# A change to a kernel

A Trainium2 kernel in raw Bass. Each change is traced through the code before it is run; then its result is given, and at the end why.

## The inputs

From the reference program:

~~~python
D_MODEL = 1024
BATCH = 1
SEQ = 128
DEPTH = 2
DEC_BATCH = 1
DEC_SEQ = 512
PAST_LEN = 128
GRID_W = 64
POS_BASE = 10000.0
N_EVEN = (DEPTH + 1) // 2
N_ODD = DEPTH // 2
N_DIR = 2
A_HEADS = 12
A_HEAD_DIM = 64
D_A = A_HEADS * A_HEAD_DIM
DECAY_LORA = 64
AAA_LORA = 64
GATE_LORA = 128
B_GROUPS = 4
B_GROUP_DIM = 64
D_B = B_GROUPS * B_GROUP_DIM
D_C = 512
CONV_WIDTH = 31
D_HEADS = 4
D_HEAD_DIM = 128
D_D = D_HEADS * D_HEAD_DIM
CHUNK = 128
N_EXPERTS = 16
D_EXPERT = 1024
EC_FACTOR = 2
RMS_EPS = 1e-6
LN_EPS = 1e-5
GN_EPS = 64e-5
kernel_name = 'hybrid_rwkv7_fnet_conformer_gmlp_ec_moe_diffusion_step'
~~~

The reference program's inputs, by name, type and shape:

~~~text
x_prompt: float32 [1, 128, 1024]
x_sample: float32 [1, 512, 1024]
state_wkv: float32 [1, 1, 2, 12, 64, 64]
c: float32 [1, 1024]
c_ctx: float32 [1024]
mod_w: float32 [2, 1024, 6144]
mod_b: float32 [2, 6144]
norm_mix: float32 [2, 1024]
norm_ffn: float32 [2, 1024]
final_norm: float32 [1024]
ev_w_in: float32 [1, 1024, 2560]
ev_w_out: float32 [1, 1024, 1024]
ev_mu_rkv: float32 [1, 3, 768]
ev_mu_wag: float32 [1, 3, 1024]
ev_w0: float32 [1, 2, 768]
ev_w1: float32 [1, 2, 1024, 64]
ev_w2: float32 [1, 2, 64, 768]
ev_a0: float32 [1, 2, 768]
ev_a1: float32 [1, 2, 1024, 64]
ev_a2: float32 [1, 2, 64, 768]
ev_g1: float32 [1, 1024, 128]
ev_g2: float32 [1, 128, 768]
ev_k_k: float32 [1, 768]
ev_k_a: float32 [1, 768]
ev_r_k: float32 [1, 12, 64]
ev_gn_w: float32 [1, 768]
ev_gn_b: float32 [1, 768]
od_w_in: float32 [1, 1024, 2048]
od_w_out: float32 [1, 1024, 1024]
od_conv_w: float32 [1, 31, 512]
od_conv_b: float32 [1, 512]
od_cln_g: float32 [1, 512]
od_cln_b: float32 [1, 512]
od_vln_g: float32 [1, 512]
od_vln_b: float32 [1, 512]
od_w_s: float32 [1, 4, 128, 128]
od_b_s: float32 [1, 4, 128]
moe_router: float32 [2, 1024, 16]
moe_router_b: float32 [2, 16]
moe_w_gate: float32 [2, 16, 1024, 1024]
moe_w_up: float32 [2, 16, 1024, 1024]
moe_w_down: float32 [2, 16, 1024, 1024]
~~~

## The kernel

This version passes the check below. Parts that the changes do not touch are left out, as marked.

~~~python
from contextlib import ExitStack, contextmanager
import numpy as np
import concourse.bass as bass
from concourse import mybir
ALU = mybir.AluOpType
ACT = mybir.ActivationFunctionType
AX = mybir.AxisListType
F32 = mybir.dt.float32
F32R = mybir.dt.float32r
U8 = mybir.dt.uint8
U32 = mybir.dt.uint32
P = 128
# ... lines 13 to 15 left out
T = NS + NP
# ... lines 17 to 19 left out
HP = 6
# ... lines 21 to 49 left out
def build(nc, t):
    ctx = ExitStack()
    with ctx:
        def sb(name, shape, dt=F32):
            return ctx.enter_context(nc.sbuf_tensor(name, shape, dt))
        lasting, passing = {}, {}
        scope = []
        def sem(name):
            if name.startswith(("slab", "act_done", "dve_done", "pool_done", "sp_done", "pe_done", "swdma")):
                if name not in lasting:
                    lasting[name] = ctx.enter_context(nc.semaphore(name))
                return lasting[name]
            if name not in passing:
                passing[name] = scope[-1].enter_context(nc.semaphore(name))
            return passing[name]
# ... lines 65 to 85 left out
        ps = ctx.enter_context(nc.psum_tensor("ps", [P, 8, 512], F32))
        psf = ps[:, :, :].rearrange("p b n -> p (b n)")
        def pair(q):
            return psf[:, q * 1024:q * 1024 + T]
# ... lines 90 to 109 left out
        def routing_scratch():
            flat = work["lora"][:, :, :].rearrange("p s n -> p (s n)")
# ... lines 112 to 117 left out
        def fold_router(dve, l):
            wr, br, parts, shifted = routing_scratch()
            wg, mean = routing_weights()
# ... lines 121 to 124 left out
            for r in range(2):
                dve.tensor_tensor(wg[:, :, r, 0:E], wr, bcast(gain[:, 2 * l + 1, :, r], 2, E), ALU.mult).then_inc(dve_done, 1)
# ... lines 127 to 131 left out
            pe.matmul(ps[:, 7, 256:256 + 2 * E], ones[:, :], routing_scratch()[3].rearrange("p r e -> p (r e)"), start=True, stop=True).then_inc(sem("bias_summed"), 1)
# ... lines 133 to 135 left out
            dve.wait_ge(sem("bias_summed"), 1).then_inc(sem("bias_summed"), -1)
# ... lines 137 to 151 left out
        def sum_and_route_first(pe):
            wg, mean = routing_weights()
# ... lines 154 to 159 left out
            for r, a, b in SEGS:
                for i in range(4):
                    route_add(pe, i, wg[:, i, r], x[:, i], (a, b), stop=i == 3 and r == 1)
        def sum_and_route_next(pe):
            wg, mean = routing_weights()
# ... lines 165 to 168 left out
            for r, a, b in SEGS:
                for i in range(3):
                    route_add(pe, i, wg[:, 4 + i, r], x[:, 4 + i], (a, b), stop=(i, r) not in ((0, 0), (1, 1), (2, 1)))
        def sum_and_route_last(pe):
            wg, mean = routing_weights()
            pe.wait_ge(sem("xsq_ready"), 1).then_inc(sem("xsq_ready"), -1)
            route_add(pe, 0, wg[:, 7, 0], x[:, 7], (0, NS), stop=True)
            route_add(pe, 3, mean, h[:, 3], (0, NS), stop=True)
            route_add(pe, 1, wg[:, 7, 1], x[:, 7], (NS, T), stop=True)
# ... lines 178 to 183 left out
        def copy_sums(act, q=3):
            act.wait_ge(sem("xsums_ready"), 1).then_inc(sem("xsums_ready"), -1)
            act.activation(h[:, 4], pair(q), ACT.Copy).then_inc(sem("xsums_copied"), 1)
# ... lines 187 to 191 left out
        def keep_busy(pe, bank, n):
            for _ in range(n):
                pe.matmul(ps[:, bank, 0:P], ident, ident, start=True, stop=True)
# ... lines 195 to 217 left out
        act_done, dve_done, pool_done, sp_done = (sem(e + "_done") for e in ("act", "dve", "pool", "sp"))
        @contextmanager
        def mixer_memory(layer):
            with ExitStack() as mem:
                mix = mem.enter_context(nc.sbuf_tensor(f"mix_{layer}", [P, KC, T], F32))
                lora = mem.enter_context(nc.sbuf_tensor(f"lora_{layer}", [P, 3, T], F32))
# ... lines 224 to 226 left out
                area = mem.enter_context(nc.sbuf_tensor(f"wk_{layer}", [P, size], F32))
                work.update(area=area, size=size, mix=mix, lora=lora, tables=tables, m8=m8)
# ... lines 229 to 237 left out
        def expert_memory(layer):
            with ExitStack() as mem:
                def tile(name, shape, dt=F32):
                    work[name] = mem.enter_context(nc.sbuf_tensor(f"{name}_{layer}", shape, dt))
# ... lines 242 to 284 left out
        def norm(l, n, prefetch=None):
            with stage() as block:
# ... lines 287 to 293 left out
                def _(pe):
                    keep_busy(pe, 0, 5)
# ... lines 296 to 352 left out
        def mod_turn(pe, parts, bank=6):
# ... lines 354 to 358 left out
        def copy_rows(act):
            act.wait_ge(sem("rows_ready"), 1).then_inc(sem("rows_ready"), -1)
            act.activation(mod_rows(), psf[:, 6 * 512:8 * 512], ACT.Copy).then_inc(sem("rows_copied"), 1)
        def take_mods(dve, a, b, bank=6):
# ... lines 363 to 376 left out
        def opening():
            mix, lora = work["mix"], work["lora"]
# ... lines 379 to 388 left out
            xm = (lora, cv(3, T))
# ... lines 390 to 396 left out
            with stage() as block:
# ... lines 398 to 511 left out
                def _(act):
# ... lines 513 to 530 left out
                    for m in range(2):
                        act.activation(ufeat[:, m], pair(1 + m), ACT.Copy).then_inc(act_done, 1)
                    act.wait_ge(act_done, 2).then_inc(act_done, -2)
                    act.sem_inc(sem("u_sbuf"), 1)
                    for tt in range(NT):
                        act.wait_ge(sem("utok_ready"), 1).then_inc(sem("utok_ready"), -1)
                        act.activation(utok[:, tt].rearrange("p m k n -> p (m k n)"), ps[:, tt % 2], ACT.Copy).then_inc(sem("utok_copied"), 1)
                    for m in range(2):
                        act.wait_ge(sem("fourier_ready"), 1).then_inc(sem("fourier_ready"), -1)
                        act.activation(mix[:, HP + m], pair(1 + m), ACT.Copy).then_inc(sem("fourier_read"), 1)
                    for s in range(3):
                        act.wait_ge(sem("lora_ready"), 1).then_inc(sem("lora_ready"), -1)
                        act.activation(lora[:, s], pair(s), ACT.Copy if s == 1 else ACT.Tanh, scale=(1.0, 1.0, 0.5)[s]).then_inc(act_done, 1)
                        done(*(("half_sigmoid",) if s == 2 else ()))
                @block.vector
                def _(dve):
                    def done(n=1):
                        dve.wait_ge(dve_done, n).then_inc(dve_done, -n)
                    def prompt(c):
                        dve.wait_ge(sem("scaled_d"), 1).then_inc(sem("scaled_d"), -1)
                        dve.tensor_scalar(h[:, c, NS:T], h[:, c, NS:T], gain[:, 0, c, 1:2], mod[:, 0, 0, c, 1:2], ALU.mult, ALU.add).then_inc(dve_done, 1)
                        done()
                        dve.sem_inc(sem("h_prompt"), 1)
                    def mixed(c):
                        d, hc = dh[:, c % 2], h[:, c]
                        dve.wait_ge(sem("h_mixed"), 1).then_inc(sem("h_mixed"), -1)
                        dve.tensor_tensor(d[:, 1:T - 1], hc[:, 0:T - 2], hc[:, 2:T], ALU.add).then_inc(dve_done, 1)
                        done()
                        dve.tensor_copy(d[:, 0:NS + 1:NS], hc[:, 1:NS + 2:NS]).then_inc(dve_done, 1)
                        dve.tensor_copy(d[:, NS - 1:T:NP], hc[:, NS - 2:T - 1:NP]).then_inc(dve_done, 1)
                        done(2)
                        dve.scalar_tensor_tensor(d, d, 0.5, hc, ALU.mult, ALU.subtract).then_inc(dve_done, 1)
                        done()
                        if c >= 2:
                            dve.wait_ge(sem("xm_used"), 1).then_inc(sem("xm_used"), -1)
                        mu = V("mu_wag").rearrange("p (s c) -> p s c", s=3)
                        for s in range(3):
                            dve.scalar_tensor_tensor(xm[c % 2][:, s], d, mu[:, s, c:c + 1], hc, ALU.mult, ALU.add).then_inc(sem("xm_ready"), 1)
                    dve.memset(mod_wide(), 0.0).then_inc(dve_done, 1)
                    done()
                    dve.wait_ge(sem("th"), 1).then_inc(sem("th"), -1)
                    cond = V("cond").rearrange("p (c r) -> p c r", r=2)
                    dve.scalar_tensor_tensor(th, th, 1.0, cond, ALU.add, ALU.mult).then_inc(dve_done, 1)
                    done()
                    dve.tensor_scalar(mod_wide()[:, :, 30:32], th, 0.5, None, ALU.mult).then_inc(dve_done, 1)
                    done()
                    dve.sem_inc(sem("scond"), 1)
                    token_rates(dve)
                    take_mods(dve, 0, EARLY)
                    take_gain(dve, 0, 0)
                    dve.wait_ge(sem("spread"), 1).then_inc(sem("spread"), -1)
                    for c in range(KC):
                        dve.tensor_tensor(h[:, c, 0:NS], x[:, c, 0:NS], pair(0)[:, 0:NS], ALU.mult).then_inc(sem("scaled"), 1)
                        dve.tensor_tensor(h[:, c, NS:T], x[:, c, NS:T], pair(0)[:, NS:T], ALU.mult).then_inc(sem("scaled_d"), 1)
                        if c:
                            prompt(c - 1)
                    prompt(KC - 1)
                    for c in range(KC):
                        mixed(c)
                    dve.wait_ge(sem("half_sigmoid"), 1).then_inc(sem("half_sigmoid"), -1)
                    dve.tensor_scalar(lora[:, 2], lora[:, 2], 0.5, 0.5, ALU.mult, ALU.add).then_inc(dve_done, 1)
                    done()
        def out_weights():
            late = Carve()(3, KC, 256)
# ... lines 595 to 601 stand in the diff
                mm = pe.matmul(pair(OUT_AT[m])[:, a:b], out_weights()[m // 2][:, c, m % 2 * P:(m % 2 + 1) * P], mix[:, (c + 1) % HP if c < HP else c, a:b], start=first, stop=last)
            return mm
        EARLY_OUT = [c for c in range(KC) if c != HP - 1]
        def even_heads():
            mix, lora, wk = work["mix"], work["lora"], work["area"]
            ca = Carve()
            mat = ca(NT, 2, 2, 4, P)
            xx = ca(NT, 2, 2, 2, HD)
            yw = ca(NT, 2, 2, HD)
            us = Carve(ca.at - NT * 4 * HD)(2, NT, P)
            assert ca.at == PAIR0[0]
            win = ca(KC, 3, P)
            w2 = ca(2, P)
            wg = ca(P)
            hpv = ca(NHPV)
            hv = ca(NHPV + 13)
            warm = ca(1)
            gnv = ca(2)
            ar = ca(2, NT, 2, P)
            nb = ca(2, NT, P)
            kp = ca(2, NT, P)
            tokm = ca(NT, 4, P)
            vtok = ca(NT, P)
            s0 = ca(2, NT, P)
            rs = ca(4, P)
            bon = ca(T)
            lw0 = ca(T)
            rel = ca(2, NT, P + 1)
            eP = ca(2, NT, P + 1)
            eN = rel
            ec = ca(2, NT)
            ctr = ca(NT)
            stin = ca(2, HD)
            sout = ca(2, HD)
            stmp = ca(2, P)
            ecc = ca(2, NT)
            proj, shf, rkv, kk = x[:, 0:2], x[:, 2:4], x[:, 4:7], x[:, 7]
            lw = (lw0, kk)
            icl = (proj[:, 0], shf[:, 0])
            ysb, yc, ysq, root, gate = proj[:, 1], proj[:, 0], lw0, rkv[:, 1], shf[:, 1]
            place = (1, 0, 0)
            HALF_MU, HALF_W0, HALF_A0, HALF_KA, ONE_MU, ONE_KA = 12, 15, 17, 20, 21, 24
            headones = C("headones")
            eye64 = C("eye64")
            tri = C("tri").rearrange("p (z n) -> p z n", z=2)
            lv = work["m8"]
            invT = lambda g, z, hh, lo, hi: xx[lo:hi, g, z, 0, hh]
# ... lines 649 to 668 left out
            with stage() as block:
                @block.sync
                def _(sp):
# ... lines 672 to 680 left out
                    def load_gate(i):
                        sp.dma_start(wg, w2v[bass.ds(i, 1), :, 2].rearrange("a p n -> p (a n)")).then_inc(sem("wg_in"), 16)
# ... lines 683 to 717 left out
                def _(pe):
# ... lines 719 to 727 left out
                    def low_ranks(s, places):
                        for a, b in halves:
                            for z, q in enumerate(places):
                                last = pe.matmul(pair(q)[:, a:b], w2[z * HD:z * HD + HD, s], lora[z * HD:z * HD + HD, s, a:b], start=True, stop=True)
                                if b == T:
                                    last.then_inc(sem("e_ready"), 1)
                    def low_rank(s, z, q):
                        for a, b in halves:
                            last = pe.matmul(pair(q)[:, a:b], w2[z * HD:z * HD + HD, s], lora[z * HD:z * HD + HD, s, a:b], start=True, stop=True)
# ... lines 737 to 777 left out
                    def heads(following):
                        def turned(tt):
                            if tt == 0:
                                pe.wait_ge(sem("gate_read"), 1).then_inc(sem("gate_read"), -1)
# ... lines 782 to 874 left out
                        if following:
# ... lines 876 to 887 left out
                        with pe.Fori(0, LEVELS - 2) as lev:
# ... lines 889 to 898 left out
                            take("x_new", 2)
                            take("yw_copied", 1)
                            correct(3)
                            middle(1)
                            take("x_new", 2)
                            take("yw_copied", 1)
                            correct(4)
                            take("yw_copied", 1)
                            middle(2)
                            if following:
                                keys(lev)
                        take("x_new", 4)
                        correct(0, False)
                        take("yw_copied", 1)
                        middle(3)
                        correct(1, False)
                        take("yw_copied", 1)
                        middle(4)
                        take("x_new", 2)
                        correct(2, False)
                        corner_middle(0)
                        take("x_new", 2)
                        take("yw_copied", 1)
                        correct(3, False)
                        corner_middle(1)
                        take("x_new", 2)
                        take("yw_copied", 1)
                        correct(4, False)
                        take("yw_copied", 1)
                        corner_middle(2)
                        take("x_new", 2)
                        take("yw_copied", 1)
                        corner_middle(3)
                        corner(0)
                        corner(1)
                        take("x_new", 2)
                        take("yw_copied", 1)
                        corner_middle(4)
                        corner(2)
                        take("yw_copied", 1)
                        corner(3)
                        take("yw_copied", 1)
                        corner(4)
                        if following:
                            slot_read()
                            low_ranks(0, (2, 1))
                        else:
# ... lines 946 to 951 stand in the diff
                                if following:
                                    ahead(3 * j)
                                pe.wait_ge(sem("r_copied"), 1).then_inc(sem("r_copied"), -1)
                            for q, (z, tt) in enumerate(cells):
                                for hh in range(2):
                                    lo, hi = hh * HD, hh * HD + HD
                                    last = pe.matmul(ps[:, 7, q * P + lo:q * P + hi], mat[:, tt, z, hh, 0], rs[:, q, lo:hi], start=True, stop=True)
                            last.then_inc(sem("u_ready"), 1)
# ... lines 960 to 966 stand in the diff
                            if j == 1:
                                pe.wait_ge(sem("s_read"), 1).then_inc(sem("s_read"), -1)
                            for q, (z, tt) in enumerate(cells):
                                pe.matmul(ps[:, 4, q * P:(q + 1) * P], tokm[:, tt, 2 + z], vtok[:, tt], start=True, stop=False)
# ... lines 971 to 977 stand in the diff
                            for z in range(2):
                                last = pe.matmul(pair(3)[:, tt * P:(tt + 1) * P], s0[:, z, tt], ar[:, z, tt, 1], start=z == 0, stop=False)
                            if following and tt + 1 in QUERY_ENDS[1:]:
                                last.then_inc(sem("ar_read"), 1)
                            for z in range(2):
                                for hh, (lo, hi) in enumerate(HALF):
                                    pe.matmul(pair(3)[lo:hi, tt * P:(tt + 1) * P], us[:, z, tt, lo:hi], mat[:, tt, z, hh, 1], start=False, stop=False)
                            if tt == 0:
                                pe.wait_ge(sem("mat_joined"), 1).then_inc(sem("mat_joined"), -1)
                            for hh, (lo, hi) in enumerate(HALF):
                                last = pe.matmul(pair(3)[lo:hi, tt * P:(tt + 1) * P], vtok[:, tt, lo:hi], mat[:, tt, 0, hh, 3], start=False, stop=True)
                        last.then_inc(sem("y_ready"), 1)
                        if following:
# ... lines 991 to 997 stand in the diff
                            last = pe.matmul(pair(2)[:, a:b], headones, ysb[:, a:b], start=True, stop=True)
# ... lines 999 to 1007 stand in the diff
                    def slabs(a, b):
                        for n in range(a, b):
                            mod_slab(pe, n)
                    pe.wait_ge(sem("slab4"), 64).then_inc(sem("slab4"), -64)
                    project(K, 0, range(KC))
                    low_ranks(0, (1, 2))
                    slabs(18, 19)
                    slot_read(2)
                    low_ranks(1, (0, 1))
                    slabs(19, 20)
                    slot_read()
                    knorm(2)
                    slot_read()
                    project(Q, 0, range(KC))
                    slabs(20, 21)
                    slot_read()
                    project(VV, 1, range(KC))
                    slabs(21, 2 * PARTS)
                    slot_read(3)
                    mod_turn(pe, PARTS - EARLY, 5)
                    for i in range(HP - 1):
                        heads(True)
                    heads(False)
                @block.scalar
                def _(act):
                    def done(*names):
                        act.wait_ge(act_done, 1).then_inc(act_done, -1)
                        for name in names:
                            act.sem_inc(sem(name), 1)
                    def copy_raw(s, q, *names, parts=None):
                        if parts:
                            act.wait_ge(sem("keys_ready"), parts).then_inc(sem("keys_ready"), -parts)
                        else:
                            act.wait_ge(sem("e_ready"), 1).then_inc(sem("e_ready"), -1)
                        if s == VV:
                            act.wait_ge(sem("icl_used"), 1).then_inc(sem("icl_used"), -1)
                        act.activation(proj[:, place[s]], pair(q), ACT.Copy).then_inc(act_done, 1)
                        done("raw_ready", "e_read", *names)
                    def scale_raw(s):
                        act.activation(rkv[:, s], proj[:, place[s]], ACT.Identity, scale=hv[:, ONE_MU + s:ONE_MU + s + 1]).then_inc(act_done, 1)
                        done("raw_scaled")
                    def decay_tanh(z, lw=lw, q=None):
                        act.wait_ge(sem("e_ready"), 1).then_inc(sem("e_ready"), -1)
                        act.activation(lw[z], pair(1 - z if q is None else q), ACT.Tanh, scale=0.5, bias=hv[:, HALF_W0 + z:HALF_W0 + z + 1]).then_inc(act_done, 1)
                        done("e_read", "lw_ready")
                    def icl_tanh(z, q, *names):
                        act.wait_ge(sem("e_ready"), 1).then_inc(sem("e_ready"), -1)
                        if z == 0:
                            act.wait_ge(sem("k_shifted"), 1).then_inc(sem("k_shifted"), -1)
                        act.activation(icl[z], pair(q), ACT.Tanh, scale=0.5, bias=hv[:, HALF_A0 + z:HALF_A0 + z + 1]).then_inc(act_done, 1)
                        done("e_read", "icl_ready", *names)
                    def rel_done():
                        act.wait_ge(sem("rel_ready"), 1).then_inc(sem("rel_ready"), -1)
                    def exps(z):
                        act.activation(eP[:, z], rel[:, z], ACT.Exp, scale=-EXPH / 2).then_inc(act_done, 1)
                        act.activation(eN[:, z], rel[:, z], ACT.Exp, scale=EXPH / 2).then_inc(act_done, 1)
                        act.wait_ge(act_done, 1).then_inc(act_done, -1)
                        done("exp_ready")
                    def k_squares():
                        act.wait_ge(sem("k_ready"), 1).then_inc(sem("k_ready"), -1)
                        act.activation(kk, rkv[:, K], ACT.Square, scale=hv[:, HPV["k_k"]:HPV["k_k"] + 1]).then_inc(act_done, 1)
                        done("sq_ready")
                    def k_root(q):
                        act.wait_ge(sem("e_ready"), 1).then_inc(sem("e_ready"), -1)
                        act.activation(kk, pair(q), ACT.Sqrt).then_inc(act_done, 1)
                        done("e_read", "knorm_root")
                    def copy_r(j, bank):
                        act.wait_ge(sem("r_ready"), 1).then_inc(sem("r_ready"), -1)
# ... lines 1076 to 1084 stand in the diff
                        act.activation(shf[:, 0], pair(1), ACT.Copy).then_inc(act_done, 1)
                        done("bonus_read", "bonus_copied")
                    def y_root():
                        act.wait_ge(sem("yvar_ready"), 1).then_inc(sem("yvar_ready"), -1)
                        act.activation(root, pair(1), ACT.Sqrt, scale=1.0 / HD, bias=eps[:, 2:3]).then_inc(act_done, 1)
                        done("yroot_ready")
                    def heads(following):
                        for tt in range(NT):
                            act.wait_ge(sem("tok_ready"), 1).then_inc(sem("tok_ready"), -1)
                            act.activation(tokm[:, tt].rearrange("p u n -> p (u n)"), ps[:, tt % 2], ACT.Copy).then_inc(act_done, 1)
                            done("tok_copied")
                            if tt == 3:
                                act.wait_ge(sem("vtok_ready"), 1).then_inc(sem("vtok_ready"), -1)
                                act.activation(vtok.rearrange("p t n -> p (t n)"), pair(1), ACT.Copy).then_inc(act_done, 1)
                                done("vtok_copied")
                        y_root()
                        act.sem_inc(sem("yvar_read"), 1)
                        copy_r(0, 1)
                        for u in range(NZ):
                            g, w = u % NT, 4 * HD if u < NZ - NT else 2 * HD
                            act.wait_ge(sem("yw_ready"), 1).then_inc(sem("yw_ready"), -1)
                            act.activation(yw[:, g].rearrange("p z h n -> p (z h n)")[:, 0:w], (middle_at(g) if u < NZ - NT else ps[:, mbank(g), 0:w]), ACT.Copy).then_inc(sem("yw_copied"), 1)
                            if following and u == NT + 2:
                                act.activation(warm, eps[:, 0:1], ACT.Tanh).then_inc(act_done, 1)
                                done()
                            if u == NZ - NT + 1:
                                act.wait_ge(sem("tail_done"), 1).then_inc(sem("tail_done"), -1)
                                if following:
                                    copy_raw(K, 0, parts=NT)
                        for first, end, bank in CORNERS:
                            n = end - first
                            act.wait_ge(sem("corner_ready"), 1).then_inc(sem("corner_ready"), -1)
                            act.activation(mat[0:HD, first:end, 0, :, 0, HD:P], ps[0:HD, bank, 0:n * P].rearrange("p (t h n) -> p t h n", t=n, h=2), ACT.Copy).then_inc(act_done, 1)
                            act.activation(mat[HD:P, first:end, 1, :, 0, 0:HD], ps[HD:P, bank, 0:n * P].rearrange("p (t h n) -> p t h n", t=n, h=2), ACT.Copy).then_inc(act_done, 1)
                            act.wait_ge(act_done, 1).then_inc(act_done, -1)
                            done("corner_copied")
                        if following:
                            act.wait_ge(sem("hv_act"), 1).then_inc(sem("hv_act"), -1)
                            scale_raw(K)
                            decay_tanh(0, q=2)
                        for j, cells in enumerate(steps):
                            if j:
                                copy_r(j, 6)
                            if following and j == ST - 1:
                                act.sem_inc(sem("states_read"), 1)
                            if following and j == 1:
                                rel_done()
                                exps(0)
                                rel_done()
                                k_squares()
                            if following and j == 2:
                                scale_raw(Q)
                            act.wait_ge(sem("u_ready"), 1).then_inc(sem("u_ready"), -1)
                            act.activation(cells_of(usf, j), ps[:, 7, 0:2 * P].rearrange("p (u n) -> p u n", u=2), ACT.Copy).then_inc(act_done, 1)
                            if j == 0:
                                act.activation(us[:, :, ST], ps[:, 7, 2 * P:4 * P].rearrange("p (u n) -> p u n", u=2), ACT.Copy).then_inc(act_done, 1)
                                act.wait_ge(act_done, 1).then_inc(act_done, -1)
                            done("u_copied")
                            if following:
                                if j == 0:
                                    decay_tanh(1, q=1)
                                    icl_tanh(0, 0)
                                    icl_tanh(1, 1)
                                if j == 1:
                                    exps(1)
                                    k_root(1)
                                    copy_raw(Q, 0)
                                if j == ST - 1:
                                    copy_raw(VV, 0, "win_free")
                                    scale_raw(VV)
                        if following:
                            act.wait_ge(sem("r_shifted"), 1).then_inc(sem("r_shifted"), -1)
                        act.wait_ge(sem("y_ready"), 1).then_inc(sem("y_ready"), -1)
# ... lines 1158 to 1167 stand in the diff
                        if not following:
                            y_root()
                    copy_raw(K, 0)
                    act.wait_ge(sem("hv_act"), 1).then_inc(sem("hv_act"), -1)
                    scale_raw(K)
                    decay_tanh(0, q=1)
                    decay_tanh(1, (lw0, bon), 2)
                    icl_tanh(0, 0)
                    icl_tanh(1, 1)
                    k_squares()
                    rel_done()
                    exps(0)
                    k_root(2)
                    rel_done()
                    exps(1)
                    copy_raw(Q, 0)
                    scale_raw(Q)
                    copy_raw(VV, 1, "win_free")
                    scale_raw(VV)
                    copy_rows(act)
                    act.wait_ge(sem("r_shifted"), 1).then_inc(sem("r_shifted"), -1)
                    act.wait_ge(sem("ahead_done"), 1).then_inc(sem("ahead_done"), -1)
                    act.sem_inc(sem("gate_read"), 1)
                    act.sem_inc(sem("gate_copied"), 1)
                    copy_bonus()
                    act.activation(ysq, rkv[:, VV], ACT.Square).then_inc(act_done, 1)
                    done("ysq_ready")
                    for i in range(HP - 1):
                        heads(True)
                    heads(False)
                @block.gpsimd
                def _(pool):
                    pool.memset(s0, 0.0).then_inc(pool_done, 1)
                    pool.memset(gnv, 0.0).then_inc(pool_done, 1)
                    pool.wait_ge(pool_done, 2).then_inc(pool_done, -2)
                    pool.sem_inc(sem("s0_zero"), 1)
                    with pool.Fori(0, HP) as i:
                        for s in (K, Q, VV):
                            src, out = proj[:, place[s]], shf[:, place[s]]
                            pool.wait_ge(sem("raw_ready"), 1).then_inc(sem("raw_ready"), -1)
                            pool.tensor_tensor(out[:, 1:T - 1], src[:, 0:T - 2], src[:, 2:T], ALU.add).then_inc(pool_done, 1)
                            pool.wait_ge(pool_done, 1).then_inc(pool_done, -1)
                            pool.tensor_copy(out[:, 0:NS + 1:NS], src[:, 1:NS + 2:NS]).then_inc(pool_done, 1)
                            pool.tensor_copy(out[:, NS - 1:T:NP], src[:, NS - 2:T - 1:NP]).then_inc(pool_done, 1)
                            pool.wait_ge(pool_done, 2).then_inc(pool_done, -2)
                            pool.sem_inc(sem("shf_ready"), 1)
                        pool.wait_ge(sem("invT_free"), 2).then_inc(sem("invT_free"), -2)
                        pool.tensor_copy(xx.rearrange("p g z k h n -> p (g z k h) n"), bcast(eye64, 1, NT * 8)).then_inc(pool_done, 1)
# ... lines 1216 to 1222 left out
                def _(dve):
# ... lines 1224 to 1295 left out
                    def key_queries(following):
                        if following:
# ... lines 1298 to 1301 left out
                    def queries(k, following):
                        a, b = QUERY_ENDS[k], QUERY_ENDS[k + 1]
                        if following:
# ... lines 1305 to 1309 left out
                        if k == len(QUERY_ENDS) - 2:
                            dve.sem_inc(sem("invT_free"), 2 if following else 1)
# ... lines 1312 to 1329 left out
                    def y_gated(slot):
                        dve.wait_ge(sem("gate_copied"), 1).then_inc(sem("gate_copied"), -1)
                        dve.tensor_tensor(mix[:, slot].rearrange("p a n -> p (a n)"), yc, gate, ALU.mult).then_inc(dve_done, 1)
# ... lines 1333 to 1361 left out
                    def heads(i, following):
# ... lines 1363 to 1372 left out
                        for q in range(NZ):
# ... lines 1374 to 1383 left out
                            if g == NT - 1:
                                for k in TAIL[lev]:
                                    tail(k, i)
                                if following and lev == LEVELS - 2:
# ... lines 1388 to 1411 left out
                        if following:
# ... lines 1413 to 1415 left out
                        if following:
# ... lines 1417 to 1420 left out
                        if following:
                            normed_k()
                        advance(2)
                        if following:
# ... lines 1425 to 1434 left out
                        if not following:
                            for k in range(4):
                                y_rate(k)
                            y_scaled()
                            y_shifted()
                            y_gated(slice(0, 1))
                    dve.wait_ge(sem("s0_zero"), 1).then_inc(sem("s0_zero"), -1)
                    vectors()
                    shift(K)
                    decay(0)
                    decay(1, (lw0, bon))
                    key_features(0)
                    key_features(1)
                    normed_k()
                    norm_features(0)
                    norm_features(1)
                    shift(Q)
                    key_queries(False)
                    for k in range(2):
                        queries(k, False)
                    shift(VV)
                    bonus_input()
                    dve.sem_inc(sem("ahead_done"), 1)
                    take_mods(dve, EARLY, PARTS, 5)
                    dve.sem_inc(sem("ymean_read"), 1)
                    for l, n in ((0, 1), (1, 0), (1, 1)):
                        take_gain(dve, l, n)
                    for i in range(HP - 1):
                        heads(i, True)
                    heads(HP - 1, False)
        def out_proj(l):
            with stage() as block:
                @block.sync
                def _(sp):
                    load_router(sp, l)
                    sp.dma_start(x[:, :, :], t["xsave"].rearrange("(c p) n -> p c n", p=P)).then_inc(sem("x_back"), 16)
                    load_raw(sp, l, 0, 0)
                    sp.wait_ge(sem("first_out_used"), 1).then_inc(sem("first_out_used"), -1)
                    for n in range(1, RAW):
                        load_raw(sp, l, 0, n)
                @block.tensor
                def _(pe):
                    for m in range(KC):
                        if m < 2:
                            last = out_chunk(pe, m, HP - 1, False, True)
                        else:
                            if m % 2 == 0:
# ... lines 1482 to 1488 stand in the diff
                                if m == 2 and c == 0:
                                    last.then_inc(sem("first_out_used"), 1)
                        last.then_inc(sem("out_ready"), 1)
                        if m == KC - 2:
                            sum_and_route_first(pe)
                    sum_and_route_next(pe)
                    pe.wait_ge(sem("out_read"), 3).then_inc(sem("out_read"), -3)
                    sum_and_route_last(pe)
                    turn_route(pe)
                @block.scalar
                def _(act):
                    for m in range(KC):
                        square_x(act, m)
                    copy_sums(act)
                @block.gpsimd
                def _(pool):
                    make_diag(pool, l)
                @block.vector
                def _(dve):
# ... lines 1508 to 1514 stand in the diff
                            dve.scalar_tensor_tensor(x[:, m, a:b], pair(OUT_AT[m])[:, a:b], mod[:, l, 2, m, r:r + 1], x[:, m, a:b], ALU.mult, ALU.add).then_inc(dve_done, 1)
                        dve.wait_ge(dve_done, 2).then_inc(dve_done, -2)
                        dve.sem_inc(sem("out_read"), 1)
                        dve.sem_inc(sem("x_ready"), 1)
        def load_raw(sp, l, i, n):
            name, ee = (("moe_w_gate", 0), ("moe_w_up", 0), ("moe_w_gate", 1), ("moe_w_up", 1), ("moe_w_down", 0), ("moe_w_down", 1))[n // 2]
            w = t[name][l].rearrange("(q e) (k c p) n -> q e k p c n", e=2, k=2, p=P)
            src = w[i, ee, n % 2] if isinstance(i, int) else w[bass.ds(i, 1), ee, n % 2].rearrange("a p c n -> p (a c) n")
            sp.dma_start(raw[:, slot(l, n)], src).then_inc(sem(f"slab_raw{slot(l, n)}"), 16)
        def fetched_rows():
            return h[:, :, :].rearrange("p c n -> p (c n)")[0:CAP, 2 * D:4 * D].rearrange("p (e n) -> p e n", e=2)
        def fetch_rows(pool, ee, e):
            idx = work["idx"]
            pool.indirect_dma_start(fetched_rows()[:, ee], None, t["hrow"][:, :], bass.IndirectOffsetOnAxis(idx[:, e:e + 1], 0)).then_inc(sem(f"swdma_x{ee}"), 16)
        def routing(l):
            idx, val, pick, hrow = work["idx"], work["val"], work["pick"], work["rows"]
            idx_a, first_wins = work["idx_a"][:, :], work["first_wins"][:, :]
            cv = Carve()
            zero = cv(D)
            aff = cv(NT, E)
            lg = cv(NT, E)
            mx = cv(NT)
            warm = cv(1)
            HALF_N = NS // 2
            left = cv(3, HALF_N, parts=80)
            vi = cv(2, CAPS, parts=80)
            turned_vi = cv(2, CAPS, parts=80)
            m8v = vi[:, 1]
            A, B, PR = slice(0, E), slice(32, 32 + E), slice(64, 64 + E)
            def route_sync(sp):
                sp.dma_start(work["count"][:, :], t["count"]).then_inc(sem("count_in"), 16)
                if l == 1:
                    load_raw(sp, l, 0, RAW - 2)
                for tt in range(NT):
                    sp.wait_ge(sem("hrow_ready"), 2).then_inc(sem("hrow_ready"), -2)
                    sp.dma_start(t["hrow"][tt * P:(tt + 1) * P, :], hrow[:, tt]).then_inc(sem("rows_out"), 16)
            def route_pool(pool):
                pool.memset(left[:, 0], -1.0).then_inc(sem("left_ready"), 1)
                pool.wait_ge(sem("rows_out"), 16 * NT).then_inc(sem("rows_out"), -16 * NT)
                pool.wait_ge(sem("idx_ready"), 1).then_inc(sem("idx_ready"), -1)
                for ee in range(2):
                    fetch_rows(pool, ee, ee)
                pool.memset(zero, 0.0).then_inc(pool_done, 1)
                pool.wait_ge(pool_done, 1).then_inc(pool_done, -1)
                pool.sem_inc(sem("zero_ready"), 1)
            def route_tensor(pe):
                def turn_x(n):
# ... lines 1562 to 1581 left out
                keep_busy(pe, 0, 14)
# ... lines 1583 to 1588 left out
                keep_busy(pe, 0, 26)
            def route_scalar(act):
# ... lines 1591 to 1600 left out
                act.activation(left[B, 0], ps[B, 6, 0:HALF_N], ACT.Copy).then_inc(sem("second_left"), 1)
                for n in range(2 * NT):
                    act.wait_ge(sem("turned"), 1).then_inc(sem("turned"), -1)
                    act.activation(hrow[:, n // 2, 512 * (n % 2):512 * (n % 2) + 512], ps[:, n % 4], ACT.Copy, scale=tokstat[:, 1, n // 2:n // 2 + 1]).then_inc(act_done, 1)
# ... lines 1605 to 1673 left out
        def experts(l):
# ... lines 1675 to 1701 left out
            with stage() as block:
# ... lines 1703 to 1775 left out
                def _(pe):
# ... lines 1777 to 1848 left out
                    keep_busy(pe, 0, 4)
# ... lines 1850 to 1869 left out
                    keep_busy(pe, 2, 9)
# ... lines 1871 to 1874 left out
                def _(act):
                    def take_y(ee):
                        act.wait_ge(sem("y_low"), 1).then_inc(sem("y_low"), -1)
                        act.wait_ge(sem(f"ys{ee}_free_low"), 1).then_inc(sem(f"ys{ee}_free_low"), -1)
                        act.activation(ys[0:CAPS, ee, 0:512], ps[0:CAPS, bank_of(DOWN, ee)], ACT.Copy).then_inc(act_done, 1)
# ... lines 1880 to 1885 left out
                    def copy_hid(ee):
                        act.wait_ge(sem("samples_turned"), 1).then_inc(sem("samples_turned"), -1)
                        act.activation(hid_slots(XS[ee])[0], turned_hid(4 * ee)[0], ACT.Copy).then_inc(sem("hT_ready"), 1)
# ... lines 1889 to 1901 left out
                    act.activation(last_y[0:CAPS, 0:512], ps[0:CAPS, bank_of(DOWN, 1)], ACT.Copy).then_inc(sem("last_low"), 1)
# ... lines 1903 to 1991 left out
        def odd_mixer():
# ... lines 1993 to 2023 left out
            with stage() as block:
# ... lines 2025 to 2036 left out
                def _(pe):
# ... lines 2038 to 2072 left out
                    keep_busy(pe, 0, 5)
# ... lines 2074 to 2161 left out
                def _(act):
# ... lines 2163 to 2218 left out
                    for k, tts in enumerate(((0, 1), (2, 3), (4,))):
                        act.wait_ge(sem("vtok_ready"), 1).then_inc(sem("vtok_ready"), -1)
                        act.activation(vtok[:, tts[0]:tts[-1] + 1], ps[:, 2 * turned(k):2 * turned(k) + len(tts)], ACT.Copy).then_inc(act_done, 1)
# ... lines 2222 to 2396 left out
        both = np.stack([np.cos(a), np.sin(a)], axis=1) / np.sqrt(n * 64.0)
# ... lines 2398 to 2442 left out
~~~

## The check

Each version is built for the chip and then run in the instruction-level simulator with its race detector on. The run must end, and the outputs must be finite and agree with the reference within bounds. A version can fail by a data race, a semaphore race, a deadlock, NaN or inf, wrong values, a read of memory that it has not written, or a refusal by the build. The simulator fills memory that was never written with NaN and refuses most reads of bytes that still belong to an earlier tile.

## Change 1, to the kernel above

~~~diff
--- before.py
+++ after.py
@@ -595,7 +595,7 @@
             return [Carve(PAIR0[0])(KC, 256)] + [late[:, q] for q in range(3)]
         def load_out(sp, q, w):
             sp.dma_start(out_weights()[q], w[:, q * 256:(q + 1) * 256].rearrange("(c p) n -> p c n", p=P)).then_inc(sem(f"slab{q}"), 16)
-        OUT_AT = (3, 2, 0, 1, 2, 0, 1, 2)
+        OUT_AT = (0, 2, 3, 1, 2, 0, 1, 2)
         def out_chunk(pe, m, c, first, last):
             mix = work["mix"]
             for a, b in ((0, NS), (NS, T)):
@@ -946,6 +946,8 @@
                             keep_busy(pe, 5, 8)
                         pe.wait_ge(sem("corner_copied"), 2).then_inc(sem("corner_copied"), -2)
                         pe.wait_ge(sem("blocks_copied"), 1).then_inc(sem("blocks_copied"), -1)
+                        if not following:
+                            pe.wait_ge(sem("slab0"), 16).then_inc(sem("slab0"), -16)
                         for j, cells in enumerate(steps):
                             if j:
                                 old_state(j, 6)
@@ -960,7 +962,7 @@
                             if following:
                                 ahead(3 * j + 1)
                             if not following:
-                                keep_busy(pe, 5, 3)
+                                out_chunk(pe, 0, EARLY_OUT[2 * j], j == 0, False)
                             pe.wait_ge(sem("u_copied"), 1).then_inc(sem("u_copied"), -1)
                             if j == ST - 1:
                                 break
@@ -971,7 +973,7 @@
                                 last = pe.matmul(ps[:, 4, q * P:(q + 1) * P], tokm[:, tt, z], us[:, z, tt], start=False, stop=True)
                             last.then_inc(sem("s_ready"), 1)
                             if not following:
-                                keep_busy(pe, 5, 5)
+                                out_chunk(pe, 0, EARLY_OUT[2 * j + 1], False, False)
                             if following:
                                 ahead(3 * j + 2)
                         for tt in range(NT):
@@ -991,7 +993,7 @@
                             slot_read()
                         pe.wait_ge(sem("wg_in"), 16).then_inc(sem("wg_in"), -16)
                         for a, b in halves:
-                            last = pe.matmul(pair(0)[:, a:b], wg, lora[:, 2, a:b], start=True, stop=True)
+                            last = pe.matmul(pair(0 if following else 1)[:, a:b], wg, lora[:, 2, a:b], start=True, stop=True)
                         last.then_inc(sem("gate_ready"), 1)
                         pe.wait_ge(sem("y_sbuf"), 1).then_inc(sem("y_sbuf"), -1)
                         for a, b in halves:
@@ -999,9 +1001,6 @@
                         last.then_inc(sem("ymean_ready"), 1)
                         if not following:
                             y_variance()
-                            pe.wait_ge(sem("slab0"), 16).then_inc(sem("slab0"), -16)
-                            for c in EARLY_OUT:
-                                out_chunk(pe, 0, c, c == 0, False)
                             pe.wait_ge(sem("ymean_read"), 1).then_inc(sem("ymean_read"), -1)
                             for c in EARLY_OUT:
                                 out_chunk(pe, 1, c, c == 0, False)
@@ -1076,9 +1075,9 @@
                         n = len(steps[j])
                         act.activation(rs[:, 0:n], ps[:, bank, 0:n * P].rearrange("p (u n) -> p u n", u=n), ACT.Copy).then_inc(act_done, 1)
                         done("r_copied")
-                    def copy_gate(*names):
+                    def copy_gate(q, *names):
                         act.wait_ge(sem("gate_ready"), 1).then_inc(sem("gate_ready"), -1)
-                        act.activation(gate, pair(0), ACT.Copy).then_inc(act_done, 1)
+                        act.activation(gate, pair(q), ACT.Copy).then_inc(act_done, 1)
                         done("gate_copied", "wg_free", *names)
                     def copy_bonus():
                         act.wait_ge(sem("bonus_sum"), 1).then_inc(sem("bonus_sum"), -1)
@@ -1158,10 +1157,10 @@
                         act.activation(ysb, pair(3), ACT.Copy).then_inc(act_done, 1)
                         done("y_sbuf", *(() if following else ("mat_free",)))
                         if following:
-                            copy_gate("gate_read")
+                            copy_gate(0, "gate_read")
                             copy_bonus()
                         else:
-                            copy_gate()
+                            copy_gate(1)
                         act.wait_ge(sem("yc_ready"), 1).then_inc(sem("yc_ready"), -1)
                         act.activation(ysq, yc, ACT.Square).then_inc(act_done, 1)
                         done("ysq_ready")
@@ -1482,7 +1481,7 @@
                                 pe.wait_ge(sem(f"slab{m // 2}"), 16).then_inc(sem(f"slab{m // 2}"), -16)
                             if m >= 4:
                                 pe.wait_ge(sem("out_read"), 2 if m == 4 else 1).then_inc(sem("out_read"), -2 if m == 4 else -1)
-                            if m == 4:
+                            if m == 5:
                                 sum_router(pe)
                             for c in range(KC):
                                 last = out_chunk(pe, m, c, c == 0, c == KC - 1)
@@ -1508,7 +1507,7 @@
                     fold_router(dve, l)
                     dve.wait_ge(sem("x_back"), 16).then_inc(sem("x_back"), -16)
                     for m in range(KC):
-                        if m == 4:
+                        if m == 5:
                             keep_route_bias(dve)
                         dve.wait_ge(sem("out_ready"), 1).then_inc(sem("out_ready"), -1)
                         for r, a, b in SEGS:
~~~

### Trace

1. The diff, hunk by hunk.
   - `OUT_AT`: chunk 0 moves from pair(3) to pair(0), and chunk 2 from pair(0) to pair(3).
   - The last head waits `slab0` before the step loop.
   - `keep_busy(pe, 5, 3)` and `keep_busy(pe, 5, 5)` become `out_chunk` calls on pair(0).
   - The last gate matmul goes to pair(1).
   - The late `slab0` wait and the chunk-0 loop go away.
   - `copy_gate` takes the pair.
   - In `out_proj`, `sum_router` and `keep_route_bias` move from m == 4 to m == 5.

2. Geometry. `pair(q)` starts at column q*1024 of 512-column banks. Token cuts of 128 with NT = 5 give T = 640, so pair(q) is all of bank 2q and 128 columns of bank 2q+1. Pair(0) is banks 0 and 1, pair(1) is 2 and 3, pair(2) is 4 and 5, pair(3) is 6 and 7.

3. Does every chunk get added once? `EARLY_OUT` is [0,1,2,3,4,6,7], seven entries. `us[:, :, ST]` filled beside the steps implies ST = 4. Trip 0 issues 0 and 1, trip 1 issues 2 and 3, trip 2 issues 4 and 6, and trip 3 issues entry 6 (c = 7) and then breaks. `j == 0` sets start only on c = 0, for both column halves. `out_proj` adds c = 5 with `out_chunk(pe, m, HP - 1, False, True)`. All eight are covered, and no index runs past the list.

4. Does anything else start a group in banks 0 or 1 while this one is open? By the Trainium skill's PSUM page, a `first_mm` clears the written bits of its whole bank on the quadrants it writes, so any such matmul would lose the sum. The loop writes bank 7 (u), bank 6 (`old_state(j, 6)`) and bank 4 (states). After it, y goes to pair(3), the gate to pair(1), the mean to pair(2), and the variance to pair(1), which `y_root` reads. `out_proj` at m = 1 uses pair(2). Banks 0 and 1 stay untouched until chunk 0 is read.

5. Are earlier readers of banks 0 and 1 finished at the first out_chunk? `copy_r(0, 1)` reads bank 1, but `done("r_copied")` makes act wait for its completion before any corner copy. PE waits `corner_copied` 2 before the loop. Every middle's copy is taken by `yw_copied` before its corner, the last before `corner(4)`. Correction reads by the vector engine precede the `x_new` that the middles take, and `blocks_copied` is waited too. The bank choices of `correct` are left out, but these waits stand whichever banks they are. Closed.

6. Is mix filled in time? c = 4 reads slot 5, the output of the fifth head, which is normalised while the last head runs. Formerly it was read after `y_variance`; now it is read in trip 2. Act executes `act.wait_ge(sem("tail_done"), 1)` at u == NZ-NT+1, ahead of the corners and of `corner_copied`, on which PE waits. Does `tail_done` cover `y_gated`? Its increment is left out. In following heads, `copy_raw(K, ...)` comes directly after that wait and releases `raw_ready`; the pool engine then overwrites `shf[:, 1]`, which is `gate`, the operand of `y_gated`. The passing code therefore needs `tail_done` after `y_gated` completes. Slots 1 to 4 are older, and slots 6 and 7 come from the opening stage. The final write by the vector engine is `slice(0, 1)`, slot 0, which no early chunk reads.

7. Can the moved `slab0` wait hang? Slab 0 sits at `PAIR0[0]`, 2048 columns, within `win` (8*3*128 = 3072), clear of `w2` and `wg`. `win_free` for the final projection comes at j == ST-1 of the preceding head, so its space is free before the last head begins. Slabs 1 to 3 lie on `mat` and need `mat_free`, which comes after `y_ready`; a load of slab 0 queued behind those would hang. The sync lines that order the loads are left out. The separate placement of slab 0 lets it load ahead of `mat_free`, and nothing printed ties it to `mat_free`. The wait still takes 16 once, and the old wait is removed, so the count balances.

8. The gate in pair(1). Earlier contents of banks 2 and 3 are consumed, by step 5. The following matmul into pair(1) is the variance, whose operand is `ysq`. Act's order is `copy_gate(1)`, completed through `done`, then the wait for `yc_ready`, the square, and `ysq_ready`. A variance matmul that reads `ysq` thus comes after the gate read. Both `copy_gate` call sites pass the pair first, matching `0 if following else 1`. Of the two calls, only the one in following heads passes `gate_read`.

9. Pair reuse in `out_proj`.
   - m = 2 writes pair(3); its last reader, the `ysb` copy, belongs to the previous stage.
   - m = 4 reuses pair(2) of m = 1 after `out_read` total 2.
   - m = 5 reuses pair(0) of m = 0 after total 3.
   - m = 6 reuses pair(1) of m = 3 after total 4.
   - m = 7 reuses pair(2) of m = 4 after total 5.

   Each total covers the old chunk.

10. The router bias matmul writes bank 7, columns 256 on, with start=True. Bank 7 now also holds the tail of chunk 2. At m == 5, PE has waited `out_read` total 3, so chunks 0 to 2 are read, and no collision remains. At m == 4 only two would have been read; the moved condition answers that.

11. Does the later `keep_route_bias` hang or race? The vector engine reaches m = 5 after reading chunk 4, and then waits `bias_summed`. PE needs only three reads to issue it, so the order resolves. Next, could `sum_and_route_first`, after m = 6, write pair(3) before the bias is read? The wait at m = 6 is total 4, chunks 0 to 3, which does not cover the bias read at the start of trip 5. It did not cover the old read at the start of trip 4 either, so the printed `out_read` counts never supplied that order. The first lines of `sum_and_route_first`, where its waits stand, are left out. If they wait on the bias read itself, the move is harmless; if they wait on a later x chunk, the margin shrinks. This stays a residual doubt.

12. Neighbours. The removed `keep_busy` calls carried no waits. The added chunks sit between `u_ready` and `u_copied`, or after `s_ready`, whose increments belong to the preceding matmuls. Operands are the same kinds as before.

13. Weighing. No printed line yields a failure. The riskiest new access is trip 2's read of mix slot 5, closed by `tail_done` through act's `corner_copied`. The remaining doubts are the sync queue's slab order and the bias-read wait, both in omitted lines. The forecast is a pass.

Verdict before the run: it passes the check (chance of passing: 83 in 100).

### Result

The version passed the check.

## Why change 1 passed

A near version failed with a data race:

~~~text
PsumBankConflict: PSUM bank conflict (core 0): PE WRITE(ps) and the earlier DVE READ(ps) both use PSUM bank 7, partitions 0-31, and nothing orders them: the earlier instruction is DVE instruction #1112 and engine PE is only synchronized with DVE instructions through #1110.
[cut]
~~~

From that version to this one:

~~~diff
--- before.py
+++ after.py
@@ -1482,5 +1482,5 @@
                             if m >= 4:
                                 pe.wait_ge(sem("out_read"), 2 if m == 4 else 1).then_inc(sem("out_read"), -2 if m == 4 else -1)
-                            if m == 4:
+                            if m == 5:
                                 sum_router(pe)
                             for c in range(KC):
@@ -1508,5 +1508,5 @@
                     dve.wait_ge(sem("x_back"), 16).then_inc(sem("x_back"), -16)
                     for m in range(KC):
-                        if m == 4:
+                        if m == 5:
                             keep_route_bias(dve)
                         dve.wait_ge(sem("out_ready"), 1).then_inc(sem("out_ready"), -1)
~~~

The move in `OUT_AT` puts chunk 2 in `pair(3)`. The vector engine therefore reads bank 7 when it adds chunk 2's last 128 columns. `sum_router` writes the same bank: `pe.matmul(ps[:, 7, 256:256 + 2 * E], ...)`. The columns are disjoint, but the message and the Trainium skill's PSUM page both guard by bank and quadrant.

At m == 4 the tensor engine has taken `out_read` 2, which covers chunks 0 and 1. At m == 5 it has taken 2 + 1 = 3, which covers chunk 2. `if m == 5:` before `sum_router(pe)` therefore orders the bias matmul behind the read.

The near version lacks just that move. Its message names a PE write and an earlier DVE read of bank 7, with DVE instruction #1112 unordered and PE synchronized through #1110. The message does not name the lines; the pair is likely the bias matmul and chunk 2's second `scalar_tensor_tensor`.

In the kernel before the change, chunk 0 held `pair(3)`, so a count of 2 was enough. `keep_route_bias` moves to m == 5 as well and cannot hang: PE issues the bias after three reads, and the vector engine waits after five.

On a chip. No chip run of this version is shown, and a pass in the simulator leaves that open.

The trace in hindsight. Step 10 decided it: "At m == 4 only two would have been read", which the near run bears out. The totals 2, 3, 4, 5 in step 9 recount correctly.

Step 6 rests on a guess: "the pool engine then overwrites `shf[:, 1]`" needs K's value, which is not printed. The `k_shifted` wait before `icl[0]` (`proj[:, 0]`) suggests that K sits at place 0. Then `copy_raw` overwrites `yc`, also an operand of `y_gated`, so the conclusion survives. Steps 5, 7 and 11 also leaned on left-out lines, and NT and ST were inferred.

The pass settles, for the simulator, the slab-order and bias-read doubts.

To carry over. When a PSUM result moves to another bank pair, list every other matmul into those banks, even at disjoint columns, and recount whether the semaphore total waited before each covers the moved result's last read.
